# A change to a kernel

A Trainium2 kernel in raw Bass. Each change is traced through the code before it is run; then its result is given, and at the end why.

## The inputs

From the reference program:

~~~python
D_MODEL = 2048
BATCH = 1
SEQ = 512
DEPTH = 1
DEC_BATCH = 8
DEC_SEQ = 1
PAST_LEN = 1024
PAGE_SIZE = 128
MIX_WIDTH = D_MODEL
C_CONV = MIX_WIDTH // 2
N_HEADS = 8
HEAD_DIM = (MIX_WIDTH - C_CONV) // N_HEADS
ATTN_W = N_HEADS * HEAD_DIM
CONV_W = 31
N_IDX_HEADS = 16
D_IDX = 64
TOPK_MAX = 256
D_FF = 4 * D_MODEL
ROPE_THETA = 10000.0
EPS = 1e-6
Q_BLOCK = 128
IN_SPLITS = (C_CONV, 2 * C_CONV, 2 * C_CONV + ATTN_W, 2 * C_CONV + 2 * ATTN_W,
             2 * C_CONV + 3 * ATTN_W, 2 * C_CONV + 3 * ATTN_W + N_IDX_HEADS * D_IDX,
             2 * C_CONV + 3 * ATTN_W + N_IDX_HEADS * D_IDX + D_IDX)
D_IN = 2 * C_CONV + 3 * ATTN_W + N_IDX_HEADS * D_IDX + D_IDX + N_IDX_HEADS
kernel_name = 'hymba_conformer_dsa_step'
F32 = jnp.float32
_drawn_inputs = setup_inputs
def setup_inputs(seed: int = 0) -> dict:
    key = jax.random.key(seed)
    ks = iter(jax.random.split(key, 32))
    def nrm(shape, scale):
        return jax.random.normal(next(ks), shape, F32) * scale
    n_pages = PAST_LEN // PAGE_SIZE
    n_used = DEC_BATCH * n_pages
    n_pool = n_used + n_used // 4
    x_prompt = nrm((BATCH, SEQ, D_MODEL), 1.0)
    x_sample = nrm((DEC_BATCH, DEC_SEQ, D_MODEL), 1.0)
    cache_k = nrm((DEPTH, n_pool, PAGE_SIZE, N_HEADS, HEAD_DIM), 1.0)
    cache_v = nrm((DEPTH, n_pool, PAGE_SIZE, N_HEADS, HEAD_DIM), 1.0)
    cache_kidx = nrm((DEPTH, n_pool, PAGE_SIZE, D_IDX), 1.0)
    state_conv = nrm((DEPTH, DEC_BATCH, CONV_W - 1, C_CONV), 0.5)
    page_table = jax.random.permutation(next(ks), n_pool)[:n_used].reshape(DEC_BATCH, n_pages).astype(jnp.int32)
    c_prompt = nrm((BATCH, D_MODEL), 1.0)
    c_sample = nrm((DEC_BATCH, D_MODEL), 1.0)
    return {
        'x_prompt': x_prompt,
        'x_sample': x_sample,
        'cache_k': cache_k,
        'cache_v': cache_v,
        'cache_kidx': cache_kidx,
        'state_conv': state_conv,
        'page_table': page_table,
        'c_prompt': c_prompt,
        'c_sample': c_sample,
        'norm1_g': 1.0 + nrm((DEPTH, D_MODEL), 0.02),
        'w_ada': nrm((DEPTH, D_MODEL, 6 * D_MODEL), D_MODEL ** -0.5),
        'b_ada': nrm((DEPTH, 6 * D_MODEL), 0.02),
        'w_in': nrm((DEPTH, D_MODEL, D_IN), D_MODEL ** -0.5),
        'conv_w': nrm((DEPTH, CONV_W, C_CONV), CONV_W ** -0.5),
        'conv_b': nrm((DEPTH, C_CONV), 0.02),
        'conv_ln_g': 1.0 + nrm((DEPTH, C_CONV), 0.02),
        'conv_ln_b': nrm((DEPTH, C_CONV), 0.02),
        'w_out': nrm((DEPTH, MIX_WIDTH, D_MODEL), MIX_WIDTH ** -0.5),
        'norm2_g': 1.0 + nrm((DEPTH, D_MODEL), 0.02),
        'w_ff1': nrm((DEPTH, D_MODEL, D_FF), D_MODEL ** -0.5),
        'w_ff2': nrm((DEPTH, D_FF, D_MODEL), D_FF ** -0.5),
        'final_g': 1.0 + nrm((D_MODEL,), 0.02),
    }
def setup_inputs(seed=0):
    import zlib
    import numpy as np
    out = dict(_drawn_inputs(seed))
    spreads = {}
    factors = {'norm1_g': 2.83,
     'conv_b': 5.823,
     'conv_ln_g': 22.468,
     'conv_ln_b': 57.193,
     'norm2_g': 9.889,
     'final_g': 21.907}
    for name, (base, spread) in spreads.items():
        noise = np.random.default_rng([zlib.crc32(name.encode()), seed]).standard_normal(out[name].shape)
        drawn = base * np.exp(spread * noise) if base else spread * noise
        out[name] = __import__('jax').numpy.asarray(drawn.astype(out[name].dtype))
    for name, factor in factors.items():
        out[name] = (out[name] * factor).astype(out[name].dtype)
    return out
~~~

## The kernel

This version passes the check below. Parts that the changes do not touch are left out, as marked.

~~~python
import concourse.bass as bass
from concourse import mybir
F32 = mybir.dt.float32
F32R = mybir.dt.float32r
U32 = mybir.dt.uint32
I32 = mybir.dt.int32
ACT = mybir.ActivationFunctionType
ALU = mybir.AluOpType
AX = mybir.AxisListType.X
ds = bass.ds
P = 128
D = 2048
KT = D // P
NP = 512
NS = 8
N = NP + NS
NH = N // 2
QT = NP // P
# ... lines 19 to 21 left out
HI = 16
DI = 64
# ... lines 24 to 35 left out
FUTURE = -1.0e38
TAKEN_BELOW = -2.0e38
MASKED = -1.0e30
SCALE = 128.0 ** -0.5
UPT = 4
# ... lines 41 to 47 stand in the diff
U_ALL = U_FF + BLOCKS * U_BLOCK
MISC_COL = 6224 - P
MISC_SKIP = P - DI - HI
ADA_FIRST = 15
ADA_OUT = KT // 2 - 1
ADA_GAP = 24 - ADA_FIRST - ADA_OUT
def build(nc, a, o):
    def at(name, shape, dt, offset):
        return nc.alloc_sbuf_tensor_at(name, shape, dt, offset=offset)
# ... lines 57 to 61 left out
    def region(start):
        here = [start]
        def put(name, shape, dt=F32):
            t = at(name, shape, dt, here[0])
# ... lines 66 to 72 left out
    a_hi = keep("a_hi", [P, KT, N], F32R)
    a_lo = keep("a_lo", [P, KT, N], F32R)
# ... lines 75 to 79 left out
    ones = keep("ones", [P, P])
# ... lines 81 to 86 left out
    X = keep.here[0]
# ... lines 88 to 104 left out
    xT = sx("xT", [P, KT, N])
    stat = region(sx.here[0])
    rstd = stat("rstd", [P, N])
    sq = stat("sq", [P, 2, N])
    cwrow = at("cwrow", [W, C], F32, stat.here[0])
    t1 = stat("t1", [P, 2, N])
    prow = at("prow", [1, NS * PAGES], I32, stat.here[0])
    hs = stat("hs", [P, KT, NS])
    arow = stat("arow", [18, 512])
    csil = at("csil", [9, D], F32, XT)
    m0 = region(X)
    q = m0("q", [P, H, N])
    k = m0("k", [P, H, N])
    conv = m0("conv", [P, CT, N])
    qiw = [at("qiw0", [P, HI // 2, NP - P], F32R, X), at("qiw1", [P, HI // 2, NP - P], F32R, X + 2 * 16640)]
    qid = at("qid", [P, HI // 2, NS], F32, X + 12288)
    sc = m0("sc", [P, 1280])
    wtok = m0("wtok", [P, QT, HI])
# ... lines 123 to 127 left out
    sm = at("sm", [H, TOPS + 1], F32, m0.here[0])
    sidx = m0("sidx", [NS, TOPS + 8])
    pq = m0("pq", [P, HI, NS])
    e0 = region(m0.here[0])
    iu = at("iu", [NS, 2, TOPS], U32, e0.here[0])
    rope = e0("rope", [P, 4, N])
    sw = e0("sw", [P, 2, N])
    kv = e0("kv", [P, 2, N])
    kiT = e0("kiT", [DI, N])
    ki_hi = e0("ki_hi", [P, NP], F32R)
    ki_lo = e0("ki_lo", [P, NP], F32R)
    wiT = e0("wiT", [HI, N])
    kvst = at("kvst", [P, 2, QT * P], F32, X + 2 * 16640)
    kvsts = at("kvsts", [NS, 2, P], F32, X + 2 * 16640 + 4096)
# ... lines 142 to 147 stand in the diff
    qisb = e0("qisb", [P, 2, HI])
    wib = e0("wib", [HI, NS])
    caus = e0("caus", [P, P])
    onehot = e0("onehot", [HI, NS, NS])
    ptab = e0("ptab", [NS, PAGES], I32)
    ptf = e0("ptf", [NS, PAGES])
    i8 = e0("i8", [NS, 2, 8], U32)
    wis8 = e0("wis8", [NS, HI])
    nw = e0("nw", [NS, HI * NS])
# ... lines 157 to 159 left out
    vh = l0("vh", [P, QT, P])
    pr = l0("pr", [P, 1280])
    qh = l0("qh", [P, N])
# ... lines 163 to 165 left out
    ua = l0("ua", [P, N])
    sg = l0("sg", [P, N])
    ust = at("ust", [P, NS, W], F32, l0.here[0])
# ... lines 169 to 180 left out
    adl = at("adl", [P, 2, 4 * 512], F32, X + 16640)
    adl_hi = at("adl_hi", [P, 2, 4 * 512], F32R, X)
    adl_lo = at("adl_lo", [P, 2, 4 * 512], F32R, X + 2 * 16640)
    b_hi = at("b_hi", [P, FB, N], F32R, X)
# ... lines 185 to 190 left out
    ps = nc.alloc_psum_tensor("ps", [P, 8, 512], F32)
# ... lines 192 to 199 left out
    free_dve, free_act = sem("free_dve"), sem("free_act")
# ... lines 201 to 206 left out
    ada_hi_done, ada_lo_done, ada_used, ada_row, ada_tr, mod_done = (
        sem("ada_hi_done"), sem("ada_lo_done"), sem("ada_used"), sem("ada_row"), sem("ada_tr"), sem("mod_done"))
    sq_done, sq_summed, var_mm, var_done, std_done, rstd_done = (
        sem("sq_done"), sem("sq_summed"), sem("var_mm"), sem("var_done"), sem("std_done"), sem("rstd_done"))
    t1_done, nhi_done, nlo_done, gain_done = sem("t1_done"), sem("nhi_done"), sem("nlo_done"), sem("gain_done")
    hs_done, hs_hi, spilled, reloaded = sem("hs_done"), sem("hs_hi"), sem("spilled"), sem("reloaded")
    swapped, wi_ready, qi_hi_done, qi_lo_done, ki_hi_done, ki_lo_done = (
        sem("swapped"), sem("wi_ready"), sem("qi_hi_done"), sem("qi_lo_done"), sem("ki_hi_done"), sem("ki_lo_done"))
    mt_tr, mt_dve, mt_act, kidx_stored = sem("mt_tr"), sem("mt_dve"), sem("mt_act"), sem("kidx_stored")
    isc_done, isc_relu, isc_added = sem("isc_done"), sem("isc_relu"), sem("isc_added")
    qis_set, pq_done, nw_mm, nw_done, kraw_in = (
        sem("qis_set"), sem("pq_done"), sem("nw_mm"), sem("nw_done"), sem("kraw_in"))
# ... lines 219 to 240 left out
    def loop(eng, n, body, first=1, last=0):
        for i in range(min(first, n)):
            body(i)
        if n - first - last == 1:
            body(first)
        elif n - first - last > 1:
            with eng.Fori(first, n - last) as i:
                body(i)
        for i in range(max(n - last, first), n):
            body(i)
# ... lines 251 to 254 left out
    def two(t):
        return t.rearrange("p (h n) -> p h n", h=2)
# ... lines 257 to 271 left out
    with nc.Block() as block:
        @block.sync
        def _(sp):
# ... lines 275 to 286 left out
            for t in range(QT):
# ... lines 288 to 297 left out
            loop(sp, ADA_FIRST, load_ada)
# ... lines 299 to 303 left out
            def in_tile(T, col):
                load(T, lambda uu: w_in[:, uu, :, ds(col, P)])
            def ada_pair(c, e, n):
                for g in range(2):
                    if isinstance(n, int) and n == 0:
                        pass
                    elif isinstance(n, int) and n > 2 * ADA_OUT:
                        sp.wait_ge(ada_used, 4 * ADA_FIRST + 2 * (n - 1) + g + 1)
                    else:
# ... lines 313 to 320 stand in the diff
                sp.dma_start(rope[:, i, :], a[name]).then_inc(const_in, 16)
# ... lines 322 to 329 stand in the diff
                in_tile(T_CONV + 2 * j + 1, C + j * P)
            conv_tiles(0)
            def conv_loop(j):
                last = isinstance(j, int) and j == CT - 1
                if last:
                    load(T_OUT, lambda uu: w_out[:, (uu + 2) % 4, :, 0:P])
                else:
                    in_tile(T_CONV + 2 * j + 2, (j + 1) * P)
# ... lines 338 to 347 left out
                if last:
                    load(T_OUT + 1, lambda uu: w_out[:, (uu + 2) % 4, :, P:2 * P])
                else:
                    in_tile(T_CONV + 2 * j + 3, C + (j + 1) * P)
            loop(sp, CT, conv_loop, last=1)
            sp.wait_ge(s_mm, H)
            ada_pair(ADA_FIRST, 0, 0)
# ... lines 355 to 360 left out
            def out_tiles(i):
                for e in range(2):
                    load(T_OUT + 2 + 2 * i + e, lambda uu: w_out[:, (uu + 2) % 4, :, ds((2 + 2 * i + e) * P, P)],
                         waits=(0, 2, None, 3))
                    if not isinstance(i, int) or i > 0:
                        ada_pair(ADA_FIRST + i + e - 1, 1 - e, 2 * i + e - 1)
# ... lines 367 to 386 left out
        def _(pool):
            def split_lo(G, gp):
                for uu in range(4):
                    pool.wait_ge(hi_done, 4 * G + uu + 1)
                    nc.gpsimd.tensor_tensor(w_lo[:, 4 * gp + uu, :, :].rearrange("p k m -> p (k m)"), raw[:, uu, :],
                                            w_hi[:, 4 * gp + uu, :, :].rearrange("p k m -> p (k m)").bitcast(F32),
                                            ALU.subtract).then_inc(lo_done, 1)
# ... lines 394 to 396 left out
            nc.gpsimd.memset(ones[:], 1.0).then_inc(ones_set, 1)
# ... lines 398 to 443 left out
        def _(act):
            def copy(out, in_):
                return nc.scalar.activation(out, in_, ACT.Copy)
            def split_hi(G, gp, which=range(4)):
                for uu in which:
                    act.wait_ge(raw_landed[uu], 16 * (G + 1))
                    if not isinstance(G, int) or G >= 2:
                        act.wait_ge(split_used, 4 * G + uu - 7)
                    copy(w_hi[:, 4 * gp + uu, :, :].rearrange("p k m -> p (k m)"), raw[:, uu, :]).then_inc(hi_done, 1)
# ... lines 453 to 466 left out
            def hs_split(n):
                act.wait_ge(hs_done, n)
                copy(a_hi[:, :, NP:N], hs[:]).then_inc(hs_hi, 1)
# ... lines 470 to 503 left out
            loop(act, ADA_FIRST // 2 - 3, lambda i: ada_chunks(3 + i), first=0)
            ada_high(ADA_FIRST - 1)
            ada_rows(ADA_FIRST - 2, 1)
            split_hi(0, 0)
            ada_rows(ADA_FIRST - 1, 0)
            split_hi(1, 1)
            act.dma_start(xspill, xT[:].rearrange("p f n -> p (f n)")).then_inc(spilled, 16)
            act.wait_ge(ada_used, 4 * ADA_FIRST)
            hs_split(1)
            norm_hi(0, 0)
            def swap(T, tp, step):
                act.wait_ge(split_used, 4 * (T + 1))
                if not isinstance(T, int) or T >= 2:
                    act.wait_ge(free_dve, T - 1)
                for p0 in range(0, P, 2 * step):
# ... lines 519 to 537 stand in the diff
            split_hi(T_MISC + 2, 0)
# ... lines 539 to 577 stand in the diff
                if not isinstance(n, int) or n >= 2:
                    act.wait_ge(kv_stored[slot], 16 * (n - slot))
                copy(kvst[:, slot, :], ps[:, 4, :])
                copy(kvsts[:, slot, :], ps[0:NS, 5, 0:P]).then_inc(kv_staged, 1)
                act.wait_ge(kv_staged, n + 1)
# ... lines 583 to 585 left out
            def k_body(i):
                for e in range(2):
                    n = 2 * i + e
                    T, tp = T_K + n, (T_K + e) % 2
                    if not (isinstance(i, int) and n == 0):
                        kv_flush(n - 1, 1 - e, kv_out[0], kvs_out[0], n - 1)
                    swap(T, tp, 64)
                    split_hi(T + 2, tp)
                    act.wait_ge(free_dve, T + 1)
                    copy(pick(k, n), kv[:, tp, :]).then_inc(k_copied, 1)
            loop(act, 4, k_body)
            def v_body(i):
                for e in range(2):
                    n = 2 * i + e
                    T, tp = T_V + n, (T_V + e) % 2
# ... lines 601 to 606 left out
                    copy(two(kv[:, tp, :]), pair(tp))
                    copy(vs[:, ds(n, 1), :].rearrange("p a n -> p (a n)"),
                         pair(tp)[:, 1, NH - NS:NH]).then_inc(free_act, 1)
                    split_hi(T + 2, tp)
            loop(act, 4, v_body)
# ... lines 612 to 628 left out
            def conv_body(j):
# ... lines 630 to 651 left out
                copy(two(ua[:]), pair(pa)).then_inc(free_act, 1)
# ... lines 653 to 669 left out
                nc.scalar.activation(two(sg[:]), pair(1 - pa), ACT.Sigmoid).then_inc(free_act, 1)
# ... lines 671 to 686 left out
            for h in range(H):
                copy(a_hi[:, CT + h, :], q[:, h, :]).then_inc(mhi, 1)
# ... lines 689 to 693 left out
            for c in range(CT):
# ... lines 695 to 701 left out
                if c >= 1:
                    act.wait_ge(mix_done, c)
                    copy(a_hi[:, c - 1, :], conv[:, c - 1, :]).then_inc(mhi, 1)
            act.wait_ge(mix_done, CT)
            copy(a_hi[:, CT - 1, :], conv[:, CT - 1, :]).then_inc(mhi, 1)
            def ada_beside(i, e):
                for g in range(2):
                    act.wait_ge(adl_landed[g], 16 * (2 * i + e - 1))
                    act.wait_ge(ada_used, 4 * (ADA_FIRST + i - 1) + 2 * e + g - 1)
# ... lines 711 to 746 left out
            act.dma_start(grow[:], a["final_g"].rearrange("(a n) -> a n", a=1).broadcast_to([P, D])).then_inc(g_in, 16)
# ... lines 748 to 761 left out
            act.wait_ge(spilled, 16)
        @block.vector
        def _(dve):
# ... lines 765 to 772 left out
            V.tensor_tensor(cT[:, :, 9:18], c_ps, cT[:, :, 0:9].bitcast(F32), ALU.subtract).then_inc(c_ready, 1)
# ... lines 774 to 784 left out
            dve.wait_ge(x_tr, 4 * QT + 1)
            V.tensor_copy(xT[:, :, NP:N], ps[:, 4, 0:KT * NS].rearrange("p (f n) -> p f n", f=KT)).then_inc(x_copied_dve, 1)
            def inv_std(n, width):
                dve.wait_ge(sq_summed, (KT, KT + CT, 2 * KT + CT)[n - 1])
                V.tensor_scalar(two(t1[:, 1, :]), ps[:, 6:8, 0:NH], 1.0 / width, EPS, ALU.mult, ALU.add).then_inc(var_done, 1)
# ... lines 790 to 796 left out
                V.scalar_tensor_tensor(rstd[:], sq[:, 0, :], 1.5, rstd[:], ALU.add, ALU.mult).then_inc(rstd_done, 1)
# ... lines 798 to 805 left out
            def mods(c, bank):
# ... lines 807 to 810 left out
                V.tensor_tensor(mod[:, ds(4 * c, 4), :], mod[:, ds(4 * c, 4), :], parts[:, :, 9:18], ALU.add).then_inc(mod_done, 1)
# ... lines 812 to 837 left out
            def normed(n, shift, between=None):
                V.tensor_tensor(hs[:], xT[:, :, NP:N], rstd[:, NP:N].unsqueeze(1).broadcast_to([P, KT, NS]), ALU.mult)
# ... lines 840 to 842 left out
                V.tensor_tensor(hs[:], hs[:], mod[:, shift:shift + KT, 1:9], ALU.add).then_inc(hs_done, 1)
                dve.drain()
                def scaled(f):
                    if f >= 2:
                        dve.wait_ge(nlo_done, (KT + 1) * n + f)
# ... lines 848 to 851 left out
                def low(f):
                    dve.wait_ge(nhi_done, KT * n + f + 1)
                    V.scalar_tensor_tensor(a_lo[:, f, 0:NP], t1[:, f % 2, 0:NP], mod[:, shift + f, 0:1],
                                           a_hi[:, f, 0:NP].bitcast(F32), ALU.add, ALU.subtract).then_inc(nlo_done, 1)
# ... lines 856 to 859 left out
                V.tensor_tensor(a_lo[:, :, NP:N], hs[:], a_hi[:, :, NP:N].bitcast(F32), ALU.subtract).then_inc(nlo_done, 1)
# ... lines 861 to 864 left out
            dve.wait_ge(ada_used, 4 * ADA_FIRST)
            normed(0, 0, lambda: (mods(ADA_FIRST - 2, 3), mods(ADA_FIRST - 1, 2)))
            add_bias(32, 4 * ADA_FIRST)
            def rotate(T, tp, cos, out):
                dve.wait_ge(swapped, T + 1)
                V.tensor_tensor(two(kv[:, tp, :]), pair(tp), two(rope[:, cos, :]), ALU.mult)
                V.tensor_tensor(sw[:, tp, :], sw[:, tp, :], rope[:, cos + 1, :], ALU.mult)
# ... lines 872 to 895 stand in the diff
            dve.drain()
            V.tensor_tensor(kiT[:], kv[0:DI, 0, :], sw[0:DI, 0, :], ALU.add).then_inc(free_dve, 1)
# ... lines 898 to 917 stand in the diff
            dve.drain()
# ... lines 919 to 942 stand in the diff
                dve.drain()
                for t in range(1, QT):
                    s_t = sc[:, off[t]:off[t] + (t + 1) * P]
                    V.match_replace(s_t, m8[:, t, :], s_t, TAKEN)
                dve.drain()
            def q_body(i):
                for e in range(2):
                    b = 2 * i + e
                    T, tp = T_Q + b, (T_Q + e) % 2
                    rotate(T, tp, 0, pick(q, b))
                    dve.wait_ge(ssum, b + 1)
                    if isinstance(i, int) and b == 0:
                        V.tensor_copy(ssc[:, 0:512], ps[0:NS, 6, :])
                        V.tensor_copy(ssc[:, 512:1024], ps[0:NS, 7, :]).then_inc(sadd, 1)
                    else:
# ... lines 958 to 966 stand in the diff
                dve.drain()
                V.max_index(i8[:, 0, :], m8[0:NS, 0, :], ssc[:, 0:NK])
                dve.drain()
                V.match_replace(ssc[:, 0:NK], m8[0:NS, 0, :], ssc[:, 0:NK], TAKEN)
                V.tensor_copy(sidx[:, ds(r * 8, 8)], i8[:, 0, :])
                dve.drain()
            def k_body(i):
                for e in range(2):
                    n = 2 * i + e
                    T, tp = T_K + n, (T_K + e) % 2
# ... lines 977 to 979 left out
                    rotate(T, tp, 0, kv[:, tp, :])
                    top_rows(2 * n)
                    top_rows(2 * n + 1)
            loop(dve, 4, k_body)
            loop(dve, 16, lambda r: top_rows(16 + r), first=0)
# ... lines 985 to 991 left out
            V.scalar_tensor_tensor(fi[:, 1, :], fi[:, 0, :], -float(PAGE), sidx[:, 0:TOPS], ALU.mult, ALU.add)
            V.tensor_scalar(fi[:, 2, :], sidx[:, 0:TOPS], float(PAST), None, ALU.is_ge)
            for page in range(PAGES):
                V.tensor_scalar(fi[:, 3, :], fi[:, 0, :], float(page), ptf[:, page:page + 1], ALU.is_equal, ALU.mult)
                dve.drain()
                V.scalar_tensor_tensor(fi[:, 1, :], fi[:, 3, :], float(PAGE), fi[:, 1, :], ALU.mult, ALU.add)
# ... lines 998 to 1000 left out
            V.tensor_tensor(pq[:, 0:H, :], q[:, :, NP:N], k[:, :, NP:N], ALU.mult).then_inc(idx_ready, 1)
# ... lines 1002 to 1006 left out
            V.scalar_tensor_tensor(snew[:], ps[0:H, 6, 32:40], SCALE, snew[:], ALU.mult, ALU.add).then_inc(snew_ready, 1)
# ... lines 1008 to 1065 left out
            def conv_body(j):
# ... lines 1067 to 1092 left out
                dve.wait_ge(free_act, T_CONV - T_V + 2 * j + 2)
                V.tensor_tensor(u[:, W - 1:W - 1 + NP], ua[:, 0:NP], sg[:, 0:NP], ALU.mult)
                V.tensor_tensor(us[:, :, W - 1], ua[:, NP:N], sg[:, NP:N], ALU.mult).then_inc(u_ready, 1)
# ... lines 1096 to 1107 left out
            for c in range(CT):
                V.tensor_tensor(conv[:, c, :], conv[:, c, :], t1[:, 0, :], ALU.subtract).then_inc(csub, 1)
            inv_std(2, C)
            def c_low(c):
                dve.wait_ge(mhi, H + c + 1)
                V.tensor_tensor(a_lo[:, c, :], conv[:, c, :], a_hi[:, c, :].bitcast(F32), ALU.subtract).then_inc(mlo, 1)
# ... lines 1114 to 1119 left out
            def residual(units, m, gate, tp):
# ... lines 1121 to 1127 left out
                V.tensor_tensor(hs[:, tp, :], acc_p[:, 1, NP - NH:NH], gs, ALU.mult).then_inc(free_dve, 1)
                dve.drain()
                V.tensor_tensor(xm[:, NP:N], xm[:, NP:N], hs[:, tp, :], ALU.add).then_inc(x_updated, 1)
# ... lines 1131 to 1158 left out
            def up(b, i):
                for e in range(2):
# ... lines 1161 to 1165 left out
                    V.tensor_tensor(two(t1[:, e, :]), two(sq[:, e, :]), pair(tp), ALU.mult).then_inc(hb_done, 1)
                    dve.wait_ge(bhi, b * FB + n + 1)
                    V.tensor_tensor(pick(b_lo, n), t1[:, e, :], pick(b_hi, n).bitcast(F32), ALU.subtract).then_inc(blo, 1)
# ... lines 1169 to 1177 left out
            for t in range(QT + 1):
                n = P if t < QT else NS
                dve.wait_ge(f_sum, t + 1)
                V.tensor_scalar(fstat[0:n, t, 1:2], fstat[0:n, t, 0:1], 1.0 / D, EPS, ALU.mult, ALU.add).then_inc(f_var, 1)
# ... lines 1182 to 1195 left out
        def _(pe):
            mm, tr = nc.tensor.matmul, nc.tensor.transpose
            def transpose(out, in_):
                n = in_.shape[0]
                return tr(out, in_, ident[0:n, 0:n])
# ... lines 1201 to 1249 left out
            def ada_chunks(i, count=2):
                for e in range(count):
# ... lines 1252 to 1259 left out
                    if not isinstance(i, int) or c > 2:
                        pe.wait_ge(mod_done, c - 2)
                    if not isinstance(i, int) or c > 0:
                        mod_tr(c - 1, 3 - e)
            def ada_beside(i, e):
                if e == 0:
                    pe.wait_ge(ada_row, ADA_FIRST + i - 1)
                for g in range(2):
                    pe.wait_ge(ada_lo_done, 4 * (ADA_FIRST + i - 1) + 2 * e + g + 1)
                    ada_group(4, 8 * e + 4 * g, adl_hi[:, g, :], adl_lo[:, g, :])
            def late_tr(c):
                pe.wait_ge(mod_done, c)
# ... lines 1272 to 1287 left out
            loop(pe, ADA_FIRST // 2 - 3, lambda i: ada_chunks(3 + i), first=0)
            ada_chunks(ADA_FIRST // 2, 1)
            pe.wait_ge(mod_done, ADA_FIRST - 2)
            mod_tr(ADA_FIRST - 1, 2)
            def halves(T, tp, gp, uu, kk, kt, x_hi, x_lo, start, stop, skip=0):
                whi, wlo = w_hi[:, 4 * gp + uu, kk, skip:P], w_lo[:, 4 * gp + uu, kk, skip:P]
                out = [ps[0:P - skip, 2 * tp + h, 0:NH] for h in range(2)]
                for w, x, first, end in ((whi, x_hi, start, False), (whi, x_lo, False, False), (wlo, x_hi, False, stop)):
                    for h in range(2):
                        last = mm(out[h], w, x[:, kt, h * NH:(h + 1) * NH], start=first, stop=end)
                return last
            def tile(T, tp, G, gp, free, mid=None, ada_part=None, skip=0, k0=0):
                if free is not None:
                    pe.wait_ge(*free)
                mids = mid if isinstance(mid, dict) else {2: mid}
                for uu in range(4):
                    if mids.get(uu) is not None:
                        mids[uu]()
                    if uu == 3 and ada_part is not None:
                        ada_part()
                    pe.wait_ge(lo_done, 4 * G + uu + 1)
                    for kk in range(4):
                        n = 4 * uu + kk
# ... lines 1311 to 1317 stand in the diff
                for n in range(n0, n1):
                    if n % 4 == 0:
                        pe.wait_ge(lo_done, 4 * (T + 1) + n // 4 + 1)
                    ready((n + k0) % KT)
                    for t in range(2):
                        pair_product(T, t, n, n % 4, k0)
            def two_tiles_end(T, ready, between=None, k0=0):
                if between is not None:
                    between(T)
                    between(T + 1)
                pe.wait_ge(lo_done, 4 * (T + 1) + 4)
                for t in range(2):
                    for n in range(KT - KU, KT):
                        if t == 0:
                            ready((n + k0) % KT)
                        last = pair_product(T, t, n, n % 4, k0)
                    last.then_inc(split_used, 4)
            def normed_ready(n):
# ... lines 1336 to 1373 stand in the diff
                    T, tp = T_Q + b, (T_Q + e) % 2
                    first = isinstance(i, int) and b == 0
# ... lines 1376 to 1382 stand in the diff
                        mm(ps[0:HI, 6, 0:HI], qisb[:, e, :], ident[:, 0:HI], start=True, stop=True)
                        for c in range(2):
# ... lines 1385 to 1395 stand in the diff
                pe.wait_ge(*ready)
                if not isinstance(n, int) or n >= 1:
                    pe.wait_ge(kv_staged, n)
                for t in range(QT):
                    transpose(ps[:, 4, t * P:(t + 1) * P], kv[:, slot_tp, t * P:(t + 1) * P])
                transpose(ps[0:NS, 5, 0:P], kv[:, slot_tp, NP:N]).then_inc(kv_tr, 1)
            def k_body(i):
                for e in range(2):
                    n = 2 * i + e
                    T, tp = T_K + n, (T_K + e) % 2
                    first = isinstance(i, int) and n == 0
                    tile(T, tp, T, tp, (free_dve, T - 1),
                         mid=None if first else lambda: kv_transposes(n - 1, 1 - tp, (free_dve, T)))
            loop(pe, 4, k_body)
            def v_body(i):
                for e in range(2):
                    n = 2 * i + e
                    T, tp = T_V + n, (T_V + e) % 2
                    if isinstance(i, int):
                        free = (free_dve, T - 1)
                        ready = (free_dve, T_V) if n == 0 else (free_act, n)
                    else:
                        free, ready = (free_act, n - 1), (free_act, n)
                    tile(T, tp, T, tp, free, mid=lambda: kv_transposes(8 + n - 1, 1 - tp, ready))
            loop(pe, 4, v_body)
            p_at = [0, 512, 896, 1152]
            def broadcast_q(jj):
# ... lines 1423 to 1426 left out
                for h in range(H):
                    last = mm(ps[:, 4 + h // 4, h % 4 * P:(h % 4 + 1) * P], qsb[:, h:h + 1].broadcast_to([P, P]), ident[:],
# ... lines 1429 to 1454 left out
            def row_output(jj):
# ... lines 1456 to 1463 left out
                mm(ps[:, 6, 304:312], ones[0:H, :], dg[:], start=True, stop=True).then_inc(pvs_mm, 1)
# ... lines 1465 to 1469 left out
            def conv_body(j):
# ... lines 1471 to 1474 left out
                else:
                    tile(Ta, pa, Ta, pa, (free_act, Ta - 1 - T_V),
                         mid={1: lambda: broadcast_q(j - 1), 2: lambda: weighted_v(j - 1)})
# ... lines 1478 to 1497 left out
                tile(Ta + 1, 1 - pa, Ta + 1, 1 - pa, (free_act, Ta - T_V),
                     mid=None if first else {2: lambda: row_weights(j - 1), 3: lambda: row_output(j - 1)})
# ... lines 1500 to 1628 left out
def constants():
# ... lines 1630 to 1632 left out
    for name, width in (("", P), ("i", DI)):
        half = width // 2
# ... lines 1635 to 1659 left out
~~~

## The check

Each version is built for the chip and then run in the instruction-level simulator with its race detector on. The run must end, and the outputs must be finite and agree with the reference within bounds. A version can fail by a data race, a semaphore race, a deadlock, NaN or inf, wrong values, a read of memory that it has not written, or a refusal by the build. The simulator fills memory that was never written with NaN and refuses most reads of bytes that still belong to an earlier tile.

## Change 1, to the kernel above

~~~diff
--- before.py
+++ after.py
@@ -41,7 +41,7 @@
 KU = 4
 RAW = 4
 SPLIT = 8
-T_QI, T_MISC, T_Q, T_K, T_V, T_CONV, T_OUT, T_FF = 0, 8, 9, 17, 25, 33, 49, 65
+T_MISC, T_QI, T_Q, T_K, T_V, T_CONV, T_OUT, T_FF = 0, 1, 9, 17, 25, 33, 49, 65
 U_FF = T_FF * UPT
 U_BLOCK = FB * UPT + KT * 2
 T_BLOCK = FB + KT
@@ -142,6 +142,7 @@
     kio = e0("kio", [P, QT * DI + DI])
     fi = at("fi", [NS, 4, TOPS], F32, e0.here[0])
     rs = e0("rs", [P, 2, 512])
+    rsd = at("rsd", [HI, 2, 512], F32, X + 2 * 16640 + 12288)
     ssc = e0("ssc", [NS, NK + 7])
     wisel = e0("wisel", [HI, NS, NS])
     qis = e0("qis", [DI, HI, NS])
@@ -313,8 +314,8 @@
                         sp.wait_ge(ada_lo_done, 4 * ADA_FIRST + 2 * (n - 1) + g + 1)
                     sp.dma_start(adl[:, g, :].rearrange("p (k n) -> p k n", k=4), w_ada[:, 2 * e + g, :, ds(c * 512, 512)]
                                  ).then_inc(adl_landed[g], 16)
-            in_tile(0, 5120)
-            in_tile(1, 5120 + P)
+            in_tile(T_MISC, MISC_COL)
+            in_tile(T_QI, 5120)
             sp.wait_ge(spilled, 16)
             sp.wait_ge(nlo_done, KT + 1)
             for i, name in enumerate(("const_cos", "const_sin", "const_icos", "const_isin")):
@@ -322,8 +323,7 @@
             sp.dma_start(caus[:], a["const_future"]).then_inc(const_in, 16)
             sp.dma_start(onehot[:], a["const_onehot"]).then_inc(const_in, 16)
             sp.dma_start(ptab[:], a["page_table"]).then_inc(const_in, 16)
-            loop(sp, 6, lambda i: in_tile(T_QI + 2 + i, 5120 + (2 + i) * P), first=0)
-            in_tile(T_MISC, MISC_COL)
+            loop(sp, 7, lambda i: in_tile(T_QI + 1 + i, 5120 + (1 + i) * P), first=0)
             loop(sp, 24, lambda i: in_tile(T_Q + i, 2048 + i * P), first=0)
             def conv_tiles(j):
                 in_tile(T_CONV + 2 * j, j * P)
@@ -519,19 +519,9 @@
                     copy(two(sw[p0:p0 + step, tp, :]), pair(tp)[p0 + step:p0 + 2 * step])
                     last = copy(two(sw[p0 + step:p0 + 2 * step, tp, :]), pair(tp)[p0:p0 + step])
                 last.then_inc(swapped, 1)
-            def qi_body(i):
-                for e in range(2):
-                    if isinstance(i, int) and i == 0:
-                        act.wait_ge(spilled, 16)
-                        act.wait_ge(nlo_done, KT + 1)
-                    swap(2 * i + e, e, 32)
-                    split_hi(2 * i + e + 2, e)
-                    act.wait_ge(free_dve, 2 * i + e + 1)
-                    copy(qiw[e][0:DI, ds(2 * i, 1), :].rearrange("p a n -> p (a n)"), kv[0:DI, e, P:NP])
-                    copy(qiw[e][DI:P, ds(2 * i + 1, 1), :].rearrange("p a n -> p (a n)"), kv[DI:P, e, P:NP]).then_inc(qi_hi_done, 1)
-            loop(act, 4, qi_body)
             act.wait_ge(split_used, 4 * (T_MISC + 1))
-            act.wait_ge(free_dve, T_MISC - 1)
+            act.wait_ge(spilled, 16)
+            act.wait_ge(nlo_done, KT + 1)
             copy(two(wiT[:]), pair(T_MISC)[DI:DI + HI]).then_inc(wi_ready, 1)
             copy(two(sw[0:32, 0, :]), pair(T_MISC)[32:64])
             copy(two(sw[32:64, 0, :]), pair(T_MISC)[0:32]).then_inc(swapped, 1)
@@ -539,39 +529,53 @@
             act.wait_ge(free_dve, T_MISC + 1)
             copy(ki_hi[0:DI, :], kiT[:, 0:NP])
             copy(ki_hi[DI:P, :], kiT[:, 0:NP]).then_inc(ki_hi_done, 1)
-            copy(qis[:].rearrange("p (m e) b -> p m e b", e=2)[:, :, 0, :], qid[0:DI, :, :])
-            copy(qis[:].rearrange("p (m e) b -> p m e b", e=2)[:, :, 1, :], qid[DI:P, :, :]).then_inc(qis_set, 1)
-            act.wait_ge(mt_tr, 1)
-            copy(kio[:, 0:QT * DI], ps[:, 6, 0:QT * DI])
-            copy(kio[0:NS, QT * DI:], ps[0:NS, 7, 0:DI]).then_inc(mt_act, 1)
-            act.wait_ge(mt_act, 1)
-            act.dma_start(o["kidx_prompt"].rearrange("l b (t p) d -> p (l b t) d", p=P),
-                          kio[:, 0:QT * DI].rearrange("p (t d) -> p t d", d=DI)).then_inc(kidx_stored, 16)
-            act.dma_start(o["kidx_sample"].rearrange("l b s d -> (l b s) d"), kio[0:NS, QT * DI:]).then_inc(kidx_stored, 16)
-            for n in range(3 * HI):
-                act.wait_ge(isc_done, n + 1)
-                if n >= 2:
-                    act.wait_ge(isc_added, n - 1)
-                w = (n % 3 + 2) * P
-                nc.scalar.activation(rs[:, n % 2, 0:w], ps[:, 4 + n % 4, 0:w], ACT.Relu, scale=DI ** -0.5).then_inc(isc_relu, 1)
+            def index_relu(m):
+                for n in range(6 * m, 6 * m + 6):
+                    act.wait_ge(isc_done, n + 1)
+                    if n >= 2:
+                        act.wait_ge(isc_added, n - 1)
+                    w = (n % 3 + 2) * P
+                    nc.scalar.activation(rs[:, n % 2, 0:w], ps[:, 4 + n % 2, 0:w], ACT.Relu, scale=DI ** -0.5).then_inc(isc_relu, 1)
+            for m in range(HI // 2):
+                T, tp, e = T_QI + m, (T_QI + m) % 2, m % 2
+                swap(T, tp, 32)
+                if m == 1:
+                    act.wait_ge(mt_tr, 1)
+                    copy(kio[:, 0:QT * DI], ps[:, 6, 0:QT * DI])
+                    copy(kio[0:NS, QT * DI:], ps[0:NS, 7, 0:DI]).then_inc(mt_act, 1)
+                    act.wait_ge(mt_act, 1)
+                    act.dma_start(o["kidx_prompt"].rearrange("l b (t p) d -> p (l b t) d", p=P),
+                                  kio[:, 0:QT * DI].rearrange("p (t d) -> p t d", d=DI)).then_inc(kidx_stored, 16)
+                    act.dma_start(o["kidx_sample"].rearrange("l b s d -> (l b s) d"), kio[0:NS, QT * DI:]).then_inc(kidx_stored, 16)
+                split_hi(T + 2, tp)
+                act.wait_ge(free_dve, T + 1)
+                copy(qiw[e][0:DI, m // 2 * 2, :], kv[0:DI, tp, P:NP])
+                copy(qiw[e][DI:P, m // 2 * 2 + 1, :], kv[DI:P, tp, P:NP]).then_inc(qi_hi_done, 1)
+                if m == HI // 2 - 1:
+                    act.wait_ge(qi_lo_done, HI // 2)
+                    copy(qis[:].rearrange("p (m e) b -> p m e b", e=2)[:, :, 0, :], qid[0:DI, :, :])
+                    copy(qis[:].rearrange("p (m e) b -> p m e b", e=2)[:, :, 1, :], qid[DI:P, :, :]).then_inc(qis_set, 1)
+                if m >= 1:
+                    index_relu(m - 1)
             def q_body(i):
                 for e in range(2):
                     b = 2 * i + e
                     T, tp = T_Q + b, (T_Q + e) % 2
                     if isinstance(i, int) and b == 0:
-                        act.wait_ge(isc_added, 3 * HI)
-                        act.wait_ge(nw_done, 1)
-                        act.wait_ge(kidx_stored, 32)
+                        act.wait_ge(pq_done, 1)
                     else:
                         act.wait_ge(ssum, b)
                     copy(qisb[e * DI:(e + 1) * DI, e, :], qis[:, :, ds(b, 1)].rearrange("p h a -> p (h a)"))
                     copy(wib[:], wisel[:, ds(b, 1), :].rearrange("p a n -> p (a n)")).then_inc(qisb_set, 1)
                     act.wait_ge(sdots, b + 1)
                     for c in range(2):
-                        last = nc.scalar.activation(rs[0:HI, c, :], ps[0:HI, 6 + c, :], ACT.Relu, scale=DI ** -0.5)
+                        last = nc.scalar.activation(rsd[:, c, :], ps[0:HI, 6 + c, :], ACT.Relu, scale=DI ** -0.5)
                     last.then_inc(srelu, 1)
                     swap(T, tp, 64)
                     split_hi(T + 2, tp)
+                    if isinstance(i, int) and b == 0:
+                        index_relu(HI // 2 - 1)
+                        act.wait_ge(kidx_stored, 32)
             loop(act, 4, q_body)
             def kv_flush(n, slot, out, out_s, h):
                 act.wait_ge(kv_tr, n + 1)
@@ -872,24 +876,6 @@
                 dve.drain()
                 V.tensor_tensor(out, kv[:, tp, :], sw[:, tp, :], ALU.add).then_inc(free_dve, 1)
             dve.wait_ge(const_in, 112)
-            def qi_low(i, e):
-                dve.wait_ge(qi_hi_done, 2 * i + e + 1)
-                for half in range(2):
-                    top, other = slice(half * DI, half * DI + DI), slice(DI - half * DI, P - half * DI)
-                    w = qiw[e][:, ds(2 * i + half, 1), :]
-                    V.tensor_tensor(w[other].rearrange("p a n -> p (a n)"), kv[top, e, P:NP],
-                                    w[top].rearrange("p a n -> p (a n)").bitcast(F32), ALU.subtract)
-                V.tensor_copy(qid[:, ds(2 * i + e, 1), :].rearrange("p a n -> p (a n)"), kv[:, e, NP:N]).then_inc(qi_lo_done, 1)
-                dve.drain()
-            def qi_body(i):
-                for e in range(2):
-                    rotate(2 * i + e, e, 2, kv[:, e, :])
-                    if e:
-                        qi_low(i, 0)
-                    elif not isinstance(i, int) or i > 0:
-                        qi_low(i - 1, 1)
-            loop(dve, 4, qi_body)
-            qi_low(3, 1)
             dve.wait_ge(swapped, T_MISC + 1)
             V.tensor_tensor(two(kv[0:DI, 0, :]), pair(T_MISC)[0:DI], two(rope[0:DI, 2, :]), ALU.mult)
             V.tensor_tensor(sw[0:DI, 0, :], sw[0:DI, 0, :], rope[0:DI, 3, :], ALU.mult)
@@ -898,20 +884,48 @@
             dve.wait_ge(ki_hi_done, 1)
             V.tensor_tensor(ki_lo[0:DI, :], kiT[:, 0:NP], ki_hi[0:DI, :].bitcast(F32), ALU.subtract)
             V.tensor_tensor(ki_lo[DI:P, :], kiT[:, 0:NP], ki_hi[0:DI, :].bitcast(F32), ALU.subtract).then_inc(ki_lo_done, 1)
-            dve.wait_ge(qis_set, 1)
-            V.tensor_tensor(pq[0:DI, :, :], qis[:], kiT[0:DI, NP:N].unsqueeze(1).broadcast_to([DI, HI, NS]), ALU.mult
-                            ).then_inc(pq_done, 1)
             V.memset(qisb[DI:P, 0, :], 0.0)
             V.memset(qisb[0:DI, 1, :], 0.0)
             dve.wait_ge(wi_ready, 1)
             V.tensor_tensor(wisel[:], onehot[:], wiT[:, NP:N].unsqueeze(1).broadcast_to([HI, NS, NS]), ALU.mult)
             dve.drain()
             V.tensor_scalar(wisel[:], wisel[:], HI ** -0.5, None, ALU.mult)
-            dve.wait_ge(mt_tr, 1)
-            V.tensor_scalar(wtok[:], ps[:, 4, 0:QT * HI].rearrange("p (t h) -> p t h", t=QT), HI ** -0.5, None, ALU.mult)
-            V.tensor_scalar(wis8[:], ps[0:NS, 5, 0:HI], HI ** -0.5, None, ALU.mult).then_inc(mt_dve, 1)
+            off = [0, P, 3 * P, 6 * P]
+            def index_add(m):
+                for n in range(6 * m, 6 * m + 6):
+                    t, h = n % 3 + 1, n // 3
+                    w = (t + 1) * P
+                    dve.wait_ge(isc_relu, n + 1)
+                    s_t = sc[:, off[t]:off[t] + w]
+                    if h == 0:
+                        V.tensor_scalar(s_t, rs[:, n % 2, 0:w], wtok[:, t, h:h + 1], None, ALU.mult).then_inc(isc_added, 1)
+                    else:
+                        V.scalar_tensor_tensor(s_t, rs[:, n % 2, 0:w], wtok[:, t, h:h + 1], s_t, ALU.mult, ALU.add
+                                               ).then_inc(isc_added, 1)
+                    if t == 3:
+                        dve.drain()
+            for m in range(HI // 2):
+                T, tp = T_QI + m, (T_QI + m) % 2
+                rotate(T, tp, 2, kv[:, tp, :])
+                if m == 1:
+                    dve.wait_ge(mt_tr, 1)
+                    V.tensor_scalar(wtok[:], ps[:, 4, 0:QT * HI].rearrange("p (t h) -> p t h", t=QT), HI ** -0.5, None, ALU.mult)
+                    V.tensor_scalar(wis8[:], ps[0:NS, 5, 0:HI], HI ** -0.5, None, ALU.mult).then_inc(mt_dve, 1)
+                dve.wait_ge(qi_hi_done, m + 1)
+                for half in range(2):
+                    top, other = slice(half * DI, half * DI + DI), slice(DI - half * DI, P - half * DI)
+                    w = qiw[m % 2][:, m // 2 * 2 + half, :]
+                    V.tensor_tensor(w[other], kv[top, tp, P:NP], w[top].bitcast(F32), ALU.subtract)
+                V.tensor_copy(qid[:, m, :], kv[:, tp, NP:N]).then_inc(qi_lo_done, 1)
+                dve.drain()
+                if m == HI // 2 - 1:
+                    dve.wait_ge(qis_set, 1)
+                    V.tensor_tensor(pq[0:DI, :, :], qis[:], kiT[0:DI, NP:N].unsqueeze(1).broadcast_to([DI, HI, NS]), ALU.mult
+                                    ).then_inc(pq_done, 1)
+                if m >= 1:
+                    index_add(m - 1)
             dve.wait_ge(nw_mm, 1)
-            V.tensor_scalar(nw[:], ps[0:NS, 5, 0:HI * NS], DI ** -0.5, 0.0, ALU.mult, ALU.max).then_inc(nw_done, 1)
+            V.tensor_scalar(nw[:], ps[0:NS, 6, 0:HI * NS], DI ** -0.5, 0.0, ALU.mult, ALU.max).then_inc(nw_done, 1)
             dve.drain()
             nw3 = nw[:].rearrange("p (h b) -> p h b", h=HI)
             V.tensor_tensor(nw3, nw3, wis8[:].unsqueeze(2).broadcast_to([NS, HI, NS]), ALU.mult)
@@ -919,24 +933,13 @@
             V.tensor_tensor(nw3, nw3, ident[0:NS, 0:NS].unsqueeze(1).broadcast_to([NS, HI, NS]), ALU.mult)
             dve.drain()
             V.tensor_reduce(ssc[:, PAST:NK], nw[:], AX, ALU.add)
-            off = [0, P, 3 * P, 6 * P]
-            for n in range(3 * HI):
-                t, h = n % 3 + 1, n // 3
-                w = (t + 1) * P
-                dve.wait_ge(isc_relu, n + 1)
-                s_t = sc[:, off[t]:off[t] + w]
-                if h == 0:
-                    V.tensor_scalar(s_t, rs[:, n % 2, 0:w], wtok[:, t, h:h + 1], None, ALU.mult).then_inc(isc_added, 1)
-                else:
-                    V.scalar_tensor_tensor(s_t, rs[:, n % 2, 0:w], wtok[:, t, h:h + 1], s_t, ALU.mult, ALU.add
-                                           ).then_inc(isc_added, 1)
-                if t == 3:
-                    dve.drain()
-            for t in range(1, QT):
-                diag = sc[:, off[t] + t * P:off[t] + (t + 1) * P]
-                V.tensor_tensor(diag, diag, caus[:], ALU.add)
-            V.tensor_scalar(sc[:, 0:P], caus[:], MASKED / FUTURE, None, ALU.mult)
-            dve.drain()
+            def index_done():
+                index_add(HI // 2 - 1)
+                for t in range(1, QT):
+                    diag = sc[:, off[t] + t * P:off[t] + (t + 1) * P]
+                    V.tensor_tensor(diag, diag, caus[:], ALU.add)
+                V.tensor_scalar(sc[:, 0:P], caus[:], MASKED / FUTURE, None, ALU.mult)
+                dve.drain()
             def top_prompt():
                 for t in range(1, QT):
                     V.max(m8[:, t, :], sc[:, off[t]:off[t] + (t + 1) * P])
@@ -958,9 +961,14 @@
                         V.tensor_tensor(ssc[:, 0:512], ssc[:, 0:512], ps[0:NS, 6, :], ALU.add)
                         V.tensor_tensor(ssc[:, 512:1024], ssc[:, 512:1024], ps[0:NS, 7, :], ALU.add).then_inc(sadd, 1)
                     dve.drain()
-                    top_prompt()
-                    top_prompt()
+                    if isinstance(i, int) and i == 0:
+                        if e == 0:
+                            index_done()
+                    else:
+                        for _ in range(3 - e):
+                            top_prompt()
             loop(dve, 4, q_body)
+            top_prompt()
             V.tensor_scalar(sc[:, P:], sc[:, P:], TAKEN_BELOW, MASKED, ALU.is_gt, ALU.mult)
             def top_rows(r):
                 V.max(m8[0:NS, 0, :], ssc[:, 0:NK])
@@ -1311,7 +1319,8 @@
                         last = halves(T, tp, gp, uu, kk, (n + k0) % KT, a_hi, a_lo, n == 0, n == KT - 1, skip)
                     last.then_inc(split_used, 1)
             def pair_product(T, t, n, kk, k0):
-                return halves(T + t, (T + t) % 2, (T + t) % 2, n // 4, kk, (n + k0) % KT, a_hi, a_lo, n == 0, n == KT - 1)
+                return halves(T + t, (T + t) % 2, (T + t) % 2, n // 4, kk, (n + k0) % KT, a_hi, a_lo, n == 0, n == KT - 1,
+                              MISC_SKIP if T + t == T_MISC else 0)
             def two_tiles_begin(T, frees, ready, n0=0, n1=KT - KU, k0=0):
                 for free in frees:
                     pe.wait_ge(*free)
@@ -1336,38 +1345,40 @@
                 def ready(kt):
                     pe.wait_ge(nlo_done, (KT + 1) * n + kt + 2)
                 return ready
-            def qi_body(i):
-                for e in range(2):
-                    T = 2 * i + e
-                    tile(T, e, T, e, (free_dve, T - 1))
-            two_tiles_begin(T_QI, [(mod_done, ADA_FIRST)], normed_ready(0))
-            two_tiles_end(T_QI, normed_ready(0))
-            with pe.Fori(1, 4) as i:
-                qi_body(i)
-            tile(T_MISC, 0, T_MISC, 0, (free_dve, T_MISC - 1), skip=MISC_SKIP)
-            pe.wait_ge(wi_ready, 1)
-            for t in range(QT):
-                transpose(ps[:, 4, t * HI:(t + 1) * HI], wiT[:, t * P:(t + 1) * P])
-            transpose(ps[0:NS, 5, 0:HI], wiT[:, NP:N])
-            pe.wait_ge(free_dve, T_MISC + 1)
-            for t in range(QT):
-                transpose(ps[:, 6, t * DI:(t + 1) * DI], kiT[0:DI, t * P:(t + 1) * P])
-            transpose(ps[0:NS, 7, 0:DI], kiT[0:DI, NP:N]).then_inc(mt_tr, 1)
-            pe.wait_ge(pq_done, 1)
-            pe.wait_ge(mt_dve, 1)
-            mm(ps[0:NS, 5, 0:HI * NS], ones[0:DI, 0:NS], pq[0:DI, :, :].rearrange("p h b -> p (h b)"), start=True, stop=True
-               ).then_inc(nw_mm, 1)
-            pe.wait_ge(ki_lo_done, 1)
-            pe.wait_ge(qi_lo_done, T_MISC)
-            pe.wait_ge(mt_act, 1)
-            pe.wait_ge(nw_done, 1)
-            for n in range(3 * HI):
-                t, h = n % 3 + 1, n // 3
-                if n >= 4:
-                    pe.wait_ge(isc_relu, n - 3)
-                w = qiw[h // 2 % 2][:, h // 4 * 2 + h % 2, (t - 1) * P:t * P]
-                mm(ps[:, 4 + n % 4, 0:(t + 1) * P], w, ki_hi[:, 0:(t + 1) * P], start=True, stop=False)
-                mm(ps[:, 4 + n % 4, 0:(t + 1) * P], w, ki_lo[:, 0:(t + 1) * P], start=False, stop=True).then_inc(isc_done, 1)
+            two_tiles_begin(T_MISC, [(mod_done, ADA_FIRST)], normed_ready(0))
+            two_tiles_end(T_MISC, normed_ready(0))
+            def misc_transposes():
+                pe.wait_ge(wi_ready, 1)
+                for t in range(QT):
+                    transpose(ps[:, 4, t * HI:(t + 1) * HI], wiT[:, t * P:(t + 1) * P])
+                transpose(ps[0:NS, 5, 0:HI], wiT[:, NP:N])
+                pe.wait_ge(free_dve, T_MISC + 1)
+                for t in range(QT):
+                    transpose(ps[:, 6, t * DI:(t + 1) * DI], kiT[0:DI, t * P:(t + 1) * P])
+                transpose(ps[0:NS, 7, 0:DI], kiT[0:DI, NP:N]).then_inc(mt_tr, 1)
+            def index_products(m, k):
+                if m == 0 and k == 0:
+                    pe.wait_ge(ki_lo_done, 1)
+                    pe.wait_ge(mt_act, 1)
+                    pe.wait_ge(mt_dve, 1)
+                pe.wait_ge(qi_lo_done, m + 1)
+                for n in (6 * m + k, 6 * m + k + 1):
+                    t, h = n % 3 + 1, n // 3
+                    if n >= 2:
+                        pe.wait_ge(isc_relu, n - 1)
+                    w = qiw[m % 2][:, m // 2 * 2 + h % 2, (t - 1) * P:t * P]
+                    mm(ps[:, 4 + n % 2, 0:(t + 1) * P], w, ki_hi[:, 0:(t + 1) * P], start=True, stop=False)
+                    mm(ps[:, 4 + n % 2, 0:(t + 1) * P], w, ki_lo[:, 0:(t + 1) * P], start=False, stop=True).then_inc(isc_done, 1)
+            def index_mids(m, two=lambda: None, three=lambda: None):
+                return {1: lambda: index_products(m, 0), 2: lambda: (index_products(m, 2), two()),
+                        3: lambda: (index_products(m, 4), three())}
+            for m in range(1, HI // 2):
+                T = T_QI + m
+                tile(T, T % 2, T, T % 2, (free_dve, T - 1), mid=misc_transposes if m == 1 else index_mids(m - 2))
+            def new_key():
+                pe.wait_ge(pq_done, 1)
+                mm(ps[0:NS, 6, 0:HI * NS], ones[0:DI, 0:NS], pq[0:DI, :, :].rearrange("p h b -> p (h b)"), start=True, stop=True
+                   ).then_inc(nw_mm, 1)
             def q_body(i):
                 for e in range(2):
                     b = 2 * i + e
@@ -1376,7 +1387,7 @@
                     def dots():
                         pe.wait_ge(ident_in, 16)
                         if first:
-                            pe.wait_ge(isc_relu, 3 * HI)
+                            pe.wait_ge(nw_done, 1)
                         pe.wait_ge(qisb_set, b + 1)
                         if not first:
                             pe.wait_ge(sadd, b)
@@ -1385,11 +1396,14 @@
                             last = mm(ps[0:HI, 6 + c, :], qisb[:, e, :],
                                       kisT[:, ds(i, 1), c * 512:(c + 1) * 512].rearrange("p a n -> p (a n)"), start=True, stop=True)
                         last.then_inc(sdots, 1)
-                    tile(T, tp, T, tp, (free_dve, T - 1), mid=dots)
+                    mid = dots
+                    if isinstance(i, int) and i == 0:
+                        mid = index_mids(7, three=dots) if e else index_mids(6, two=new_key, three=dots)
+                    tile(T, tp, T, tp, (free_dve, T - 1), mid=mid)
                     pe.wait_ge(ident_in, 16)
                     pe.wait_ge(srelu, b + 1)
                     for c in range(2):
-                        last = mm(ps[0:NS, 6 + c, :], wib[:], rs[0:HI, c, :], start=True, stop=True)
+                        last = mm(ps[0:NS, 6 + c, :], wib[:], rsd[:, c, :], start=True, stop=True)
                     last.then_inc(ssum, 1)
             loop(pe, 4, q_body)
             def kv_transposes(n, slot_tp, ready):
~~~

### Trace

1. Hunks in order.
 - Constants: T_MISC becomes 0 and T_QI 1.
 - `rsd` [16,2,512] F32 is added at X+33280+12288.
 - SP: tile 0 loads MISC_COL, tile 1 loads 5120, then a loop of 7 for the other QI tiles.
 - ACT: the misc part comes first, then eight QI trips with `index_relu(m-1)`. `q_body` waits `pq_done`, uses `rsd`, and runs `index_relu(7)` in b=0.
 - DVE: misc first, `index_add(m-1)` inside the QI trips, `nw` from bank 6, `index_done` in b=0, and a new `top_prompt` distribution.
 - PE: `pair_product` skips for T_MISC. Transposes sit in tile 2, index products in tiles 3 to 10 (banks 4 and 5), `new_key` in bank 6, and `dots` at uu=3 for b=0 and 1.

2. Tile numbers and columns. SP's loop gives T_QI+1+i = 2..8 with columns 5120+128(1+i), so QI tile m has heads 2m and 2m+1. MISC_COL is 6096; skip 48 leaves columns 6144..6223, which are 64 for ki and 16 for wi. `halves` writes ps[0:80], and readers take [0:DI] and [DI:DI+HI]. In `pair_product`, tile 0 goes to banks 0 and 1, tile 1 to banks 2 and 3; only t=0 skips. The body of `pair` is left out; with argument 0 it can only name the first pair here.

3. Counts at the start. `two_tiles_end` adds 4 to `split_used` per tile. ACT misc waits 4. `split_hi(2,0)` waits 4*2+uu-7 = 1..4, met. `swapped` is 1 after misc and DVE waits 1; `free_dve` becomes 1. ACT m=0: swap(1) waits split_used 8 and swapped becomes 2; `rotate(1)` waits 2 and makes free_dve 2. `split_hi(3,1)` waits 5..8. The removed ACT wait on free_dve T_MISC-1 would now be -1. The spilled and nlo_done waits, which protect `sw` and `wiT` over the old activations, moved to misc ahead of both writes.

4. Are banks 4 to 7 free when the transposes come as early as tile 2? `wi_ready` comes from ACT after `ada_rows`, in ACT order. free_dve 1 comes after the `mods` and `inv_std` reads on DVE. Tile 2 itself waits free_dve 1, so bank 0 has been read by DVE, and by ACT because DVE waited `swapped`. Ordered.

5. First index trip. ACT m=1: swap(2) (split_used 12), then mt_tr, copies of banks 6 and 7, split_hi(4,0), free_dve 3, qiw, `index_relu(0)`. DVE m=1: rotate(2), mt_tr, wtok from bank 4, wis8 from bank 5, mt_dve, qi_lo_done 2, `index_add(0)`. PE tile 3 needs split_hi(3), issued in ACT m=0. Its mids wait ki_lo_done, mt_act, mt_dve and qi_lo_done 1, none of which needs tile 3. n=0 and 1 go to banks 4 and 5; n=2 waits isc_relu 1, n=3 waits 2, n=5 waits 4. ACT relu n=2 waits isc_added 1. No cycle.

6. Middle trip, m=4 on ACT and DVE: tile T=5, split_hi(7), index_relu(3) for n=18..23. The products come from PE tile 6, which needs split_hi(6), issued at m=3 before that trip's relus, and free_dve 5, from rotate(4) at m=3. They wait qi_lo_done 4. The split always precedes the relus that depend on the next tile.

7. Last QI trip, m=7. ACT: swap(8) waits split_used 36; split_hi(10,0); free_dve 9; qiw; qi_lo_done 8; qis; then index_relu(6). DVE: rotate(8), qi_lo_done 8, qis_set, pq_done, index_add(6), nw_mm. PE tile 9: n=36,37 at uu=1, n=38,39 plus `new_key` at uu=2, n=40,41 then `dots` at uu=3. Can `new_key` block the relus? pq_done precedes index_add(6) on DVE and depends only on ACT's qis copy, which precedes index_relu(6). nw_mm is therefore issued before DVE needs it. `dots` waits nw_done, which needs isc_relu 42, from products issued before it. It then waits qisb_set 1, which ACT issues after index_relu(6). It completes.

8. b=0 into b=1. ACT: sdots 1, rsd, srelu 1, swap(9) (split_used 40, reached as `dots` blocks no further), split_hi(11,1), index_relu(7). PE issues ssum 1, then tile 10, whose weights were split at m=7; it waits free_dve 9. DVE b=0: rotate(9), ssum 1, sadd 1, index_done. Products n=42..47 are fed by both. `dots` of b=1 comes after n=47 and waits qisb_set 2 and sadd 1. ACT reaches b=1 after relu 47 and kidx_stored 32. Clear of deadlock.

9. Does q overwrite live qiw? q[b] covers X+2080b. b=0 and 1 cover bytes 0..4160, slots 0 to 2 of qiw0, belonging to m=0 and m=2. The m=6 slots are bytes 9216..12288, and DVE has passed isc_relu 42 before rotate(9). The m=7 pair is in qiw1 at X+33280, outside q. qid at 12288..12544 falls under q[5] and q[6], after ACT's qis copy.

10. `rsd`: X+45568 to X+49664. qiw1 ends at 45568, conv at 49920, so neither qiw1 nor `sc` is touched. The place of `arow` rests on the left-out start of its region, but its early use ends before mod_done 15, which PE awaits before tile 0; its late use follows the attention. ACT rewrites rsd only after ssum b. Tensors in the left-out layout lines cannot be checked.

11. `rs` reuse: relu n waits isc_added n-1, so n-2 has been consumed. Bank 4+n%2 is rewritten after isc_relu n-1, relu n-2 being its reader. Each qiw slot is written once, and slot m//2*2+h%2 in qiw[m%2] agrees with h=2m or 2m+1.

12. Bank 6: mt_act precedes products(0), hence `new_key`; nw_done precedes `dots`. ACT touches neither 6 nor 7 in between. Banks 4 and 5 are read by DVE before mt_dve.

13. Were lost waits covering qisb or wisel? Their memset and multiply now precede pq on DVE with drains between, and ACT waits pq_done. DVE same-engine reads: wtok and wis8 have the drain after qid before use; s_t repeats at distance three with a drain at t==3; the VectorE page says a pipeline flush alone gives no visibility, and these are explicit drains.

14. Operands: `kv[top]` and `w[top]` start on the same partition, 0 or 64, so both SBUF inputs share a quadrant. `rsd` rows start at 0. PSUM is touched by PE, ACT and DVE only, as the Trainium skill's PSUM page requires.

15. top_prompt count: before, 2*8 = 16. Now i=1..3 gives 3+2 each, 15, plus one after the loop, 16. The first comes after index_done. Same 128 values.

16. Weighing: no fault found. The riskiest access is the product/relu/add chain across tiles 9 and 10 with bank 6 shared; `pe.wait_ge(nw_done, 1)` and `pe.wait_ge(isc_relu, n - 1)` close it. What remains is unseen layout around `rsd` and the earlier first writes of `rs` and `sc`. The forecast is a pass.

Verdict before the run: it passes the check (chance of passing: 83 in 100).

### Result

The version passed the check.

## Why change 1 passed

A near version deadlocked:

~~~text
DeadlockException: Deadlock detected!
simulate(): machine quiescent with 8 timeline(s) still parked — deadlock:
  Core 0: ACT waits for PE, PE waits for ACT.
  The program has branches, so an instruction said to be still to come may never run.
  Core 0: ACT is stuck at I-2193 (EventSemaphore, just before kernel.py:538): isc_done (Sem164) is 46 and must be >= 47. PE I-7287 (Matmult, kernel.py:1371) would add 1, but comes 30 instructions after I-7255, where PE is stuck; 1 more instruction would add to it.
[cut]
~~~

From that version to this one:

~~~diff
--- before.py
+++ after.py
@@ -1399,5 +1399,5 @@
                     mid = dots
                     if isinstance(i, int) and i == 0:
-                        mid = index_mids(7, two=dots) if e else index_mids(6, two=new_key, three=dots)
+                        mid = index_mids(7, three=dots) if e else index_mids(6, two=new_key, three=dots)
                     tile(T, tp, T, tp, (free_dve, T - 1), mid=mid)
                     pe.wait_ge(ident_in, 16)
~~~

The change could most easily have broken at the second q tile, b = 1. There PE still issues the index products n = 42..47 and then `dots`, and `dots` waits `qisb_set` 2 before its first matmul.

ACT gives that second increment only at the top of its own b = 1. Before that, at the end of b = 0, it runs `index_relu(HI // 2 - 1)`, which waits `isc_done` 43 to 48. All six products must therefore be issued before `dots`. The line `mid = index_mids(7, three=dots) if e else index_mids(6, two=new_key, three=dots)` does this: `index_products(m, 4)`, with n = 46 and 47, comes before `three()`.

The near version had `two=dots`. PE then issued n = 42..45 and reached `dots` before n = 46 and 47. The message shows `isc_done` at 46 where ACT needs 47, with the Matmult that would add 1 still behind the point where PE is stuck. The message as printed does not name PE's semaphore, but it says that PE waits for ACT, and of the waits of `dots` not already met at b = 0 only `qisb_set` is raised by ACT.

At b = 0 the order also holds: `new_key` follows `pq_done`, and `dots` follows all products of m = 6, so ACT can finish `index_relu(6)` and reach its first `qisb_set`.

The deciding rule comes from the code: each engine issues in program order, so a wait must not precede work that its setter needs. A chip run was not made.

The trace in hindsight. The forecast was right. Step 8 decided it: "`dots` of b=1 comes after n=47 and waits qisb_set 2 and sadd 1", with ACT reaching b = 1 only after relu 47. Step 7 made the matching check for b = 0. Step 16 names `nw_done` and `isc_relu` as the closing waits; what prevents the near version's deadlock is the order `three=dots`, which step 8 holds. In step 10 the place of `arow` rests on the left-out start of its region. The pass settles, for the simulator, the doubts about layout around `rsd` and the earlier first writes of `rs` and `sc`.

To carry over. When work of one pipeline is interleaved as hooks into another's tiles, check for each hook's wait that its setter, in its own program order, needs nothing that the waiting engine issues after that hook, above all in the last trips, where the two pipelines overlap.
